# A change to a kernel

A Trainium2 kernel in raw Bass. Each change is traced through the code before it is run; then its result is given, and at the end why.

## The inputs

From the reference program:

~~~python
D_MODEL = 1024
BATCH = 1
SEQ = 1024
DEPTH = 2
DEC_BATCH = 1
DEC_SEQ = 32
PAST_LEN = 128
CHUNK = 64
N_MIXERS = 2
N_LAYERS_A = (DEPTH + 1) // 2
N_LAYERS_B = DEPTH // 2
A_HEADS = 16
A_HEAD_DIM = D_MODEL // A_HEADS
A_KV_HEADS = 4
A_GROUP = A_HEADS // A_KV_HEADS
IDX_HEADS = 8
IDX_DIM = 64
TOPK_MAX = 256
A_QBLOCK = CHUNK
A_Q_COLS = A_HEADS * A_HEAD_DIM
A_KV_COLS = A_KV_HEADS * A_HEAD_DIM
IDX_Q_COLS = IDX_HEADS * IDX_DIM
A_SPLITS = (A_Q_COLS, A_Q_COLS + A_KV_COLS, A_Q_COLS + 2 * A_KV_COLS,
            A_Q_COLS + 2 * A_KV_COLS + IDX_Q_COLS, A_Q_COLS + 2 * A_KV_COLS + IDX_Q_COLS + IDX_DIM)
A_IN_COLS = A_SPLITS[-1] + IDX_HEADS
IDX_SCALE = IDX_DIM ** -0.5 * IDX_HEADS ** -0.5
B_HEADS = 8
B_HEAD_DIM = D_MODEL // (2 * B_HEADS)
B_QBLOCK = 128
B_IN_COLS = 3 * B_HEADS * 2 * B_HEAD_DIM
D_FF = -(-8 * D_MODEL // (3 * 256)) * 256
PLE_DIM = 256
ALPHA = (2 * DEPTH) ** 0.25
BETA = (8 * DEPTH) ** -0.25
LN_EPS = 1e-5
_drawn_inputs = setup_inputs
def setup_inputs(seed: int = 0) -> dict:
    key = jax.random.key(seed)
    ks = jax.random.split(key, 24)
    n = jax.random.normal
    f32 = jnp.float32
    return {
        'x_prompt': n(ks[0], (BATCH, SEQ, D_MODEL), f32),
        'x_sample': n(ks[1], (DEC_BATCH, DEC_SEQ, D_MODEL), f32),
        'cache_a_k': n(ks[2], (N_LAYERS_A, DEC_BATCH, PAST_LEN, A_KV_HEADS, A_HEAD_DIM), f32),
        'cache_a_v': n(ks[3], (N_LAYERS_A, DEC_BATCH, PAST_LEN, A_KV_HEADS, A_HEAD_DIM), f32),
        'cache_a_kidx': n(ks[4], (N_LAYERS_A, DEC_BATCH, PAST_LEN, IDX_DIM), f32),
        'cache_b_k': n(ks[5], (N_LAYERS_B, DEC_BATCH, PAST_LEN, B_HEADS, 2 * B_HEAD_DIM), f32),
        'cache_b_v': n(ks[6], (N_LAYERS_B, DEC_BATCH, PAST_LEN, B_HEADS, 2 * B_HEAD_DIM), f32),
        'p_prompt': n(ks[7], (DEPTH, BATCH, SEQ, PLE_DIM), f32),
        'p_sample': n(ks[8], (DEPTH, DEC_BATCH, DEC_SEQ, PLE_DIM), f32),
        'a_w_in': n(ks[9], (N_LAYERS_A, D_MODEL, A_IN_COLS), f32) * D_MODEL ** -0.5,
        'a_w_out': n(ks[10], (N_LAYERS_A, A_Q_COLS, D_MODEL), f32) * (A_Q_COLS ** -0.5 * BETA),
        'b_w_in': n(ks[11], (N_LAYERS_B, D_MODEL, B_IN_COLS), f32) * D_MODEL ** -0.5,
        'b_lambda': n(ks[12], (N_LAYERS_B, 4, B_HEAD_DIM), f32) * 0.1,
        'b_subln': 1.0 + 0.02 * n(ks[13], (N_LAYERS_B, 2 * B_HEAD_DIM), f32),
        'b_w_out': n(ks[14], (N_LAYERS_B, 2 * B_HEADS * B_HEAD_DIM, D_MODEL), f32) * ((2 * B_HEADS * B_HEAD_DIM) ** -0.5 * BETA),
        'ffn_w13': n(ks[15], (DEPTH, D_MODEL, 2 * D_FF), f32) * D_MODEL ** -0.5,
        'ffn_w2': n(ks[16], (DEPTH, D_FF, D_MODEL), f32) * (D_FF ** -0.5 * BETA),
        'ple_w_proj': n(ks[17], (DEPTH, PLE_DIM, D_MODEL), f32) * (PLE_DIM ** -0.5 * BETA),
        'ple_w_gate': n(ks[18], (DEPTH, D_MODEL, D_MODEL), f32) * D_MODEL ** -0.5,
        'ln_gain': 1.0 + 0.02 * n(ks[19], (DEPTH, 2, D_MODEL), f32),
        'ln_bias': 0.02 * n(ks[20], (DEPTH, 2, D_MODEL), f32),
    }
def setup_inputs(seed=0):
    import zlib
    import numpy as np
    out = dict(_drawn_inputs(seed))
    spreads = {}
    factors = {}
    for name, (base, spread) in spreads.items():
        noise = np.random.default_rng([zlib.crc32(name.encode()), seed]).standard_normal(out[name].shape)
        drawn = base * np.exp(spread * noise) if base else spread * noise
        out[name] = __import__('jax').numpy.asarray(drawn.astype(out[name].dtype))
    for name, factor in factors.items():
        out[name] = (out[name] * factor).astype(out[name].dtype)
    return out
~~~

## The kernel

This version passes the check below. Parts that the changes do not touch are left out, as marked.

~~~python
import itertools
import math
from contextlib import ExitStack
import concourse.bass as bass
from concourse import mybir
ALU = mybir.AluOpType
ACT = mybir.ActivationFunctionType
F32 = mybir.dt.float32
F32R = mybir.dt.float32r
BF16, I16, I32 = mybir.dt.bfloat16, mybir.dt.int16, mybir.dt.int32
P = 128
D = 1024
KC = D // P
SEQ, NEW, PAST = 1024, 32, 128
TOK = SEQ + NEW
PIECES = 3
SLOTS = 6
TP = TOK // PIECES
QT = SEQ // P
SAMPLE = QT
CHUNK = 64
KV = 4
IDXH, IDXD = 8, 64
# ... lines 24 to 41 left out
QI0, KI0 = 1536, 2048
KEYCOLS = TOK + PAST
VBLK = QT + 2
VNEW, VCACHE = QT, QT + 1
# ... lines 46 to 49 left out
def logit_parts(tile):
    if tile == SAMPLE:
        return [(0, P, TOK), (P, NEW, SEQ)]
    L = keys_of(tile)
# ... lines 54 to 74 left out
def load_unit(c, sp, phase, i, u, parts, kc):
    s, n = turn(phase, i, u)
    sp.wait_ge(c.split[s], 2 * n + 2)
    for dst, src in parts:
        sp.dma_start(dst(c.w_raw[s][:, 0:kc]), src).then_inc(c.loaded[s], 32 // len(parts))
def whole(t):
# ... lines 81 to 95 left out
def piece_done(c, mm, t, sem, s):
    mm.then_inc(sem, 1) if t < PIECES - 1 else mm.then_inc(c.used[s], 1)
def await_piece(c, eng, phase, i, u, t, sem, before):
    if t < PIECES - 1:
        eng.wait_ge(sem, 2 * before + t + 1)
# ... lines 101 to 103 left out
def product(c, out, terms):
    last, n = None, 0
    for (wh, wl), (xh, xl) in terms:
        for w, x in ((wh, xh), (wh, xl), (wl, xh)):
            last = c.nc.tensor.matmul(out, w, x, start=(n == 0), stop=(n == 3 * len(terms) - 1))
            n += 1
    return last
def unit_product(c, out, s, kc, xh, xl, t, cols=P):
    return product(c, out, [((c.w_hi[s][:, k, 0:cols], c.w_lo[s][:, k, 0:cols]),
                             (xh[:, k, piece(t)], xl[:, k, piece(t)])) for k in range(kc)])
def piece(t):
    return slice(TP * t, TP * t + TP)
def bank(c, b, n=512):
    return c.psum[:, 512 * b:512 * b + n]
A_BLOCKS = {"keys": 19072, "vals": 28544, "v_col": 38944, "rows": 43168, "small": 47264, "shared": 47776}
def load_index(c):
# ... lines 120 to 126 left out
    qi = c.at("qi", [P, 4, TOK], F32, base)
    ki = c.at("ki", [P, KEYCOLS], F32, base + 16896)
    kw_nat = c.at("kiw_nat", [P, 9, 72], F32, base + 21632)
    cache = c.at("kidx_cache", [P, IDXD], F32, base + 24224)
    kw = c.at("kiw", [72, TOK], F32, A_BLOCKS["v_col"])
    c.qi, c.ki = qi, ki
    s_x = [c.sem(f"x_loaded{j}") for j in range(4)]
    s_par = c.sem("params_loaded")
    s_t, s_hi, s_lo = c.sem("x_transposed"), c.sem("x_hi_done"), c.sem("x_lo_done")
    s_c, s_l = c.sem("const_steps"), c.sem("lambda_steps")
    s_p, s_q, s_k = c.sem("idx_pieces"), c.sem("idx_queries_copied"), c.sem("idx_keys_copied")
    s_kw, s_nt, s_nat = c.sem("kiw_copied"), c.sem("kiw_transposed"), c.sem("kiw_nat_done")
    s_ca, s_out = c.sem("kidx_cache_loaded"), c.sem("kidx_stored")
# ... lines 140 to 145 stand in the diff
        return slice(P * t, P * t + rows(t))
    def half_bank(t, b):
        n = rows(t)
        return bank(c, RING[(2 * t + b) % 4], 4 * n).rearrange("p (k t) -> p k t", k=4)
    def sync(sp):
        def x_tile(t):
# ... lines 152 to 161 stand in the diff
        weights(0)
        for t in (3, 4, 5):
# ... lines 164 to 172 left out
        sp.dma_start(cache[:, :], c.dram["cache_a_kidx"][0, 0]).then_inc(s_ca, 16)
        for u in (2, 3, 4):
            weights(u)
        for x in (0, 1):
            load_unit(c, sp, "attnA", 0, x, [(whole, w[:, :, 1024 + P * x:1024 + P * x + P])], KC)
        sp.wait_ge(s_nat, 3)
        sp.dma_start(c.dram["new_a_kidx_prompt"][0, 0].rearrange("(t p) d -> p t d", p=P),
                     kw_nat[:, 0:QT, 0:IDXD]).then_inc(s_out, 16)
        sp.dma_start(c.dram["new_a_kidx_sample"][0, 0], kw_nat[0:NEW, QT, 0:IDXD]).then_inc(s_out, 16)
    def pool(g):
        nc.gpsimd.memset(c.zeros[:, :], 0.0).then_inc(s_c, 1)
        nc.gpsimd.memset(c.ident[:, :], 0.0).then_inc(s_c, 1)
# ... lines 185 to 192 left out
        for u in range(5):
            split_unit(c, g, "index", 0, u, KC)
    def tensor(pe):
        def turn_x(t):
            n = rows(t)
            pe.wait_ge(s_x[GROUP[t]], 16 * GROUP.count(GROUP[t]))
            for b in (0, 1):
                if t >= 2:
                    pe.wait_ge(s_lo, 2 * t + b - 3)
                for k in range(4):
                    mm = nc.tensor.transpose(half_bank(t, b)[:, k], nat[0:n, t, P * (4 * b + k):P * (4 * b + k) + P],
                                             c.ident[0:n, 0:n])
                mm.then_inc(s_t, 1)
        def project(u, t):
            s = unit_ready(c, pe, "index", 0, u)
            if u == 0:
                pe.wait_ge(s_lo, (6, 12, 18)[t])
# ... lines 210 to 217 stand in the diff
        pe.wait_ge(s_c, 4)
        for t in range(4):
            turn_x(t)
        project(0, 0)
        turn_x(4)
        turn_x(5)
        project(0, 1)
# ... lines 225 to 246 stand in the diff
                act.wait_ge(s_t, 2 * t + b + 1)
# ... lines 248 to 257 stand in the diff
        for t in (6, 7, 8):
# ... lines 259 to 271 stand in the diff
        for x in range(8):
            for m in (0, 1):
                head = 4 * (2 * (x // 4) + m) + x % 4
                nc.vector.memset(c.q_scale[64 * m:64 * m + 64, x:x + 1], -0.125 * 2.0 ** ((head + 1) / 2))
        for t in range(9):
            for b in (0, 1):
                v.wait_ge(s_hi, 2 * t + b + 1)
                nc.vector.tensor_tensor(c.x_lo[:, 4 * b:4 * b + 4, tokens(t)], half_bank(t, b),
                                        c.x_hi[:, 4 * b:4 * b + 4, tokens(t)].bitcast(F32), ALU.subtract).then_inc(s_lo, 1)
        v.wait_ge(s_c, 5)
        nc.vector.scalar_tensor_tensor(out=c.dist[:, :], in0=c.dist[:, :], scalar=-1.0, in1=c.dist[:, :],
                                       op0=ALU.mult, op1=ALU.max).then_inc(s_c, 1)
        v.wait_ge(s_par, 80)
        for m in (0, 1):
            nc.vector.tensor_tensor_reduce(lamp[:, :], lam[:, P * m:P * m + 64], lam[:, P * m + 64:P * m + P],
                                           1.0, 0.0, ALU.mult, ALU.add, lsum[:, m:m + 1]).then_inc(s_l, 1)
# ... lines 288 to 291 left out
        nc.vector.tensor_scalar(c.rms_gain[:, :], c.params[:, 64:65], 1.0 - LAMBDA_INIT, None,
                                ALU.mult).then_inc(s_lo, 1)
        for t in range(PIECES):
            v.wait_ge(s_kw, t + 1)
            for m in (0, 1):
                nc.vector.tensor_copy(ki[64 * m:64 * m + 64, piece(t)], kw[0:64, piece(t)]).then_inc(s_k, 1)
        v.wait_ge(s_nt, 3)
        nc.vector.tensor_copy(kw_nat[:, 0:7, :], bank(c, 6, 504).rearrange("p (t n) -> p t n", n=72)).then_inc(s_nat, 1)
        nc.vector.tensor_copy(kw_nat[:, 7, :], bank(c, 7, 72)).then_inc(s_nat, 1)
        nc.vector.tensor_copy(kw_nat[0:NEW, 8, :], c.psum[0:NEW, 512 * 7 + 72:512 * 7 + 144]).then_inc(s_nat, 1)
        v.wait_ge(s_nat, 3)
        nc.vector.tensor_scalar(c.idx_w[:, 0:QT, :], kw_nat[:, 0:QT, 64:72], IDX_SCALE, None, ALU.mult).then_inc(s_nat, 1)
        nc.vector.tensor_scalar(c.idx_w[0:NEW, QT, :], kw_nat[0:NEW, QT, 64:72], IDX_SCALE, None,
                                ALU.mult).then_inc(s_nat, 1)
        v.wait_ge(s_l, 3)
        nc.vector.tensor_tensor(c.neg_lam[:, :], lsum[:, 3:4], lsum[:, 2:3], ALU.subtract).then_inc(s_l, 1)
# ... lines 308 to 315 stand in the diff
        sp.wait_ge(s_nt, 3)
        sp.wait_ge(s_k, 8)
        sp.wait_ge(s_l, 4)
    def constants_set(v):
        v.wait_ge(s_c, 6)
        v.wait_ge(s_nat, 5)
    c.keys_ready, c.banks_read, c.inputs_read, c.constants_set = keys_ready, banks_read, inputs_read, constants_set
    c.kidx_stored = lambda eng: eng.wait_ge(s_out, 32)
    return sync, pool, tensor, scalar, vector
def mixer_a(c):
    nc = c.nc
    name = "attnA"
    keys = c.at("keysA", [P, 2, KEYCOLS], F32, A_BLOCKS["keys"])
    vals = c.at("valsA", [P, VBLK, KV, 65], F32, A_BLOCKS["vals"])
    v_col = c.at("v_colA", [P, TOK], F32, A_BLOCKS["v_col"])
# ... lines 331 to 344 left out
    bits = level[:, :].bitcast(I32)
    bound = c.psum[:, 512:518]
# ... lines 347 to 353 stand in the diff
    queries = c.o_col
    S = lambda n: c.sem(n + "A")
    s_dot, s_relu, s_acc, s_top = c.sem("dots"), c.sem("relu_done"), c.sem("scores_added"), c.sem("top_steps")
    s_level, s_signs, s_flip, s_mask = S("level_set"), S("signs_counted"), S("scores_flipped"), S("mask_steps")
    s_piece, s_drained, s_rt, s_rows = S("pieces"), S("pieces_read"), S("rows_transposed"), S("rows_read")
    s_ones, s_cache, s_kout, s_vout = S("ones_set"), S("cache_loaded"), [S("k_rows_stored0"), S("k_rows_stored1")], S("v_rows_stored")
    s_logit, s_read, s_exp = S("logits"), S("logits_read"), S("exp_done")
    s_tr, s_cpa, s_cpv, s_pv = S("probs_transposed"), S("probsT_act"), S("probsT_dve"), S("outputs")
# ... lines 362 to 368 left out
    subs = [(n, t, part) for n in range(12) for t in range(PIECES) for part in range(3)]
    cells = [(t, ch, part) for t in (7, 6, 5, 4, 3, 2, SAMPLE) for ch in range(4)
# ... lines 371 to 378 stand in the diff
    ranked = list(range(2, QT))
    slope = lambda c2, m, h: 2.0 ** (-(4 * (2 * c2 + m) + h + 1) / 2)
# ... lines 381 to 384 left out
        at = P * (QT - 1 - t) if t < QT else SEQ - 2 * P
# ... lines 386 to 388 left out
    def key_parts(t):
        if t == SAMPLE:
            return [(0, P, TOK), (P, NEW, SEQ)]
        L = keys_of(t)
# ... lines 393 to 395 left out
    def cell_keys(x):
        t, _, part = cells[x]
        if t == SAMPLE:
            return PAST + NEW, [(0, P, TOK), (P, NEW, SEQ)]
# ... lines 400 to 406 stand in the diff
        c2, j, i = p // 4, p // 2 % 2, p % 2
        return t, c2, j, i
# ... lines 409 to 411 left out
    def turns(g):
        gs = groups(g // 8)
        return [(m, j) for m in (0, 1) for j in range(len(gs))]
    turns_before, act_before, dve_before = [0], [0], [0]
    for g in range(STEPS):
        n = len(turns(g))
# ... lines 418 to 423 stand in the diff
        return (range(0, 4), range(4, 8), (QT,))[r]
    def sync(sp):
        def weights(n):
# ... lines 427 to 432 left out
            else:
                at = (1024 if kind == "K" else 1280) + P * x
                parts = [(whole, w[:, :, at:at + P])]
            load_unit(c, sp, name, *unit(n), parts, KC)
        def k_out(x, r):
            k = 3 * x + r
            sp.wait_ge(s_rows, row_order.index((x, r)) + 1)
# ... lines 440 to 467 left out
            split_unit(c, g, name, *unit(n), KC)
    def tensor(pe):
# ... lines 470 to 477 stand in the diff
                    rows = slice(64 * m, 64 * m + 64)
                    mm = nc.tensor.matmul(cell_bank(x, m, n, a, size), c.qi[rows, ch, q:q + n],
                                          c.ki[rows, key:key + size], start=True, stop=True)
                    if a == parts[-1][0]:
                        mm.then_inc(s_dot, 1)
# ... lines 483 to 491 stand in the diff
                mm = nc.tensor.matmul(o, x[s][:, k, :], y[:, k, piece(t)], start=(j == 0), stop=(j == 23))
            if part == 2:
                piece_done(c, mm, t, s_piece, s)
            if (n, t, part) in ROWS_AFTER:
                turn_rows(*ROWS_AFTER[(n, t, part)])
        def turn_rows(n, r):
            k = row_order.index((n, r))
            kind, x = UNITS[n]
            pe.wait_ge(s_drained, 3 * n + (2, 3, 3)[r])
# ... lines 501 to 503 left out
            for j, t in enumerate(row_tiles(r)):
                cols = height(t)
                src = keys[:, x, P * t:P * t + cols] if kind == "K" else v_col[:, P * t:P * t + cols]
# ... lines 507 to 511 left out
        def logits(g):
# ... lines 513 to 517 left out
            for a, size, key in parts:
                for m in (0, 1):
                    rows = slice(64 * m, 64 * m + 64)
                    mm = nc.tensor.matmul(c.psum[0:n, 1024 * m + a:1024 * m + a + size],
                                          queries[rows, 4 * c2 + 2 * i + j, q:q + n], keys[rows, c2, key:key + size],
                                          start=True, stop=True)
                    if a == parts[-1][0]:
                        mm.then_inc(s_logit, 1)
# ... lines 526 to 535 stand in the diff
                                         c.ident[0:n, 0:n])
            mm.then_inc(s_tr, 1)
        def multiply(g, k):
            t, c2, jj, i = heads(g)
            n = height(t)
            m, j = turns(g)[k]
# ... lines 542 to 550 left out
            for x, blk in enumerate(gs[j]):
                size = NEW if blk == VNEW else P
                mm = nc.tensor.matmul(c.psum[0:n, at:at + 65], pt[0:size, k, x, 0:n], vals[0:size, blk, 2 * c2 + m, :],
                                      start=(j == 0 and x == 0), stop=(j == len(gs) - 1 and x == len(gs[j]) - 1))
            mm.then_inc(s_pv, 1)
        def turn_outputs(grp):
            t = grp // 4
            n = height(t)
            pe.wait_ge(s_norm, grp + 1)
            for m in (0, 1):
                mm = nc.tensor.transpose(bank(c, 6 + grp % 2)[:, P * m:P * m + n],
                                         o_nat[0:n, grp % 2, m].rearrange("p i d -> p (i d)"), c.ident[0:n, 0:n])
            mm.then_inc(s_ot, 1)
        c.keys_ready(pe)
        for x in range(len(cells)):
            dots(x)
            if x == min(sub_after):
# ... lines 568 to 584 stand in the diff
                    turn_over(g - 2, k + 2)
            if g >= 4 and g % 2 == 0:
                turn_outputs((g - 4) // 2)
    def scalar(act):
        def drain(n, t):
# ... lines 590 to 596 stand in the diff
                ins = nc.scalar.activation(v_col[:, piece(t)], src, ACT.Copy)
            else:
                c2, h = x // 4, x % 4
                ins = nc.scalar.activation(queries[:, 4 * c2 + 2 * (h % 2) + h // 2, piece(t)], src, ACT.Copy,
                                           scale=c.q_scale[:, x:x + 1])
            ins.then_inc(s_drained, 1)
        def rows(n, r):
            kind, x = UNITS[n]
            k = row_order.index((n, r))
# ... lines 606 to 619 left out
            else:
                ins = nc.scalar.activation(vals[0:NEW, VNEW, 2 * x:2 * x + 2, 0:64],
                                           b[0:NEW, 0:P].rearrange("p (h d) -> p h d", h=2), ACT.Copy)
            ins.then_inc(s_rows, 1)
        def after(sub):
            n, t, part = sub
            if part == 2:
                drain(n, t)
            if sub in ROWS_AFTER:
                rows(*ROWS_AFTER[sub])
# ... lines 630 to 633 left out
            nc.scalar.activation(prob[0:n, sl, m, 0:L], prob[0:n, sl, m, 0:L], ACT.Exp,
                                 bias=lowest[0:n, 2 * sl + m:2 * sl + m + 1], scale=-1.0).then_inc(s_exp, 1)
        def copy_turned(g, k):
# ... lines 637 to 642 stand in the diff
                nc.scalar.activation(pt[0:NEW, k, 1, 0:NEW], b[0:NEW, 1, 0:NEW], ACT.Copy).then_inc(s_cpa, 1)
            else:
                e = len(groups(t)[j])
                nc.scalar.activation(pt[:, k, 0:e, :], b[:, 0:e], ACT.Copy).then_inc(s_cpa, 1)
        def take_output(grp):
# ... lines 648 to 651 left out
            src = bank(c, 6 + grp % 2, 2 * P).rearrange("p (m q) -> p m q", m=2)[:, :, 0:n]
            dst = c.o_col[:, 4 * c2:4 * c2 + 4, P * t:P * t + n].rearrange("p (m j) q -> p m j q", j=2)[:, :, j]
            nc.scalar.activation(dst, src, ACT.Copy).then_inc(s_oe, 1)
# ... lines 655 to 664 stand in the diff
        act.wait_ge(s_flip, 1)
# ... lines 666 to 671 stand in the diff
        for b in range(31):
            act.wait_ge(s_level, b + 1)
# ... lines 674 to 678 left out
            for sub in in_pass(b):
                after(sub)
        for g in range(STEPS + 3):
            n = len(turns(g - 2)) if 2 <= g < STEPS + 2 else 0
# ... lines 683 to 687 left out
                copy_turned(g - 2, 2)
            if g < STEPS:
# ... lines 690 to 695 stand in the diff
        for t in (0, 1):
            nc.vector.tensor_copy(score(t), dist_of(t)).then_inc(s_top, 1)
# ... lines 698 to 701 left out
        for x, (t, ch, part) in enumerate(cells):
            n, L, size = height(t), keys_of(t), cell_keys(x)[0]
            sums = score(t)[:, 512 * part:512 * part + size]
            for m in (0, 1):
                h = 2 * ch + m
                if m == 0:
# ... lines 708 to 717 stand in the diff
                nc.vector.memset(score(t)[0:64, L - CHUNK:L], BARRED).then_inc(s_flip if t == ON_ACT[0] else s_top, 1)
                done += t != ON_ACT[0]
# ... lines 720 to 735 left out
        nc.vector.tensor_scalar(sign[:, :], above[:, :], 2.0, -1.0, ALU.mult, ALU.add).then_inc(s_flip, 1)
# ... lines 737 to 745 left out
        for t in ON_DVE:
            nc.vector.tensor_scalar(score(t), score(t), sign[:, t - 2:t - 1], None, ALU.mult).then_inc(s_top, 1)
        done += ND
        v.wait_ge(s_top, done)
        v.sem_inc(s_level, 1)
        for b in range(31):
# ... lines 752 to 760 left out
            nc.vector.tensor_scalar(level_bits[:, :], missed[:, :], 0.0, float(2 ** bit), ALU.is_lt,
                                    ALU.mult).then_inc(s_top, 1)
            v.wait_ge(s_top, done + 2)
            nc.vector.scalar_tensor_tensor(out=bits, in0=level_bits[:, :], scalar=2 ** bit // 2, in1=bits,
                                           op0=ALU.bitwise_or, op1=ALU.bitwise_xor).then_inc(s_level, 1)
            done += 2
            v.wait_ge(s_level, b + 2)
        nc.vector.tensor_scalar(level[:, ND:6], level[:, ND:6], -1.0, None, ALU.mult).then_inc(s_top, 1)
        v.wait_ge(s_top, done + 1)
        nc.vector.scalar_tensor_tensor(out=level[:, :], in0=level[:, :], scalar=TINY, in1=level[:, :], op0=ALU.is_ge,
                                       op1=ALU.mult).then_inc(s_mask, 1)
# ... lines 772 to 774 left out
        def settle():
# ... lines 776 to 778 left out
            nc.vector.tensor_scalar(above[:, a], level[:, a], 1.25 * 2.0 ** -24, None, ALU.mult).then_inc(s_mask, 1)
# ... lines 780 to 792 left out
            nc.vector.tensor_tensor(above[:, a], above[:, a], missed[:, a], ALU.mult).then_inc(s_mask, 1)
# ... lines 794 to 797 left out
        def masking(t):
# ... lines 799 to 803 left out
            nc.vector.tensor_scalar(y, y, level[:, j:j + 1], sign[:, j:j + 1], ALU.subtract, ALU.mult).then_inc(s_mask, 1)
# ... lines 805 to 821 left out
            nc.vector.scalar_tensor_tensor(out=tied, in0=order, scalar=count[:, j:j + 1], in1=tied, op0=ALU.is_gt,
                                           op1=ALU.mult).then_inc(s_mask, 1)
# ... lines 824 to 835 left out
        def mask_sample():
# ... lines 837 to 846 left out
            nc.vector.tensor_scalar(y, y, TAKEN_BELOW, BIG, ALU.is_ge, ALU.mult).then_inc(s_mask, 1)
# ... lines 848 to 852 left out
        def read_logits(g, m):
# ... lines 854 to 856 left out
            nc.vector.tensor_tensor_reduce(prob[0:n, sl, m, 0:L], c.psum[0:n, 1024 * m:1024 * m + L], score(t),
                                           slope(c2, m, 2 * j + i), -LOWEST, ALU.add, ALU.min,
                                           lowest[0:n, 2 * sl + m:2 * sl + m + 1]).then_inc(s_read, 1)
        def copy_turned(g, k):
# ... lines 861 to 866 stand in the diff
                nc.vector.tensor_copy(pt[0:NEW, k, 1, 0:NEW], b[0:NEW, 1, 0:NEW]).then_inc(s_cpv, 1)
            else:
                e = len(groups(t)[j])
                nc.vector.tensor_copy(pt[:, k, 0:e, :], b[:, 0:e]).then_inc(s_cpv, 1)
        def scale_outputs(grp):
            n = height(grp // 4)
            v.wait_ge(s_pv, turns_before[2 * grp + 2])
# ... lines 874 to 877 left out
            nc.vector.tensor_tensor(o_nat[0:n, grp % 2].rearrange("p m i d -> p (m i) d"), o[:, :, 0:64],
                                    inv.to_broadcast([n, 4, 64]), ALU.mult).then_inc(s_norm, 1)
        c.kidx_stored(v)
# ... lines 881 to 910 left out
def attention_b(c):
    nc = c.nc
    at = 0
# ... lines 914 to 931 left out
    late = c.late
    assert at <= SAMPLE_OUT
    assert c.base + at <= c.end, (c.base + at, c.end)
    S = lambda n: c.sem(n + "B")
    s_piece, s_col, s_hi, s_drained = S("pieces"), S("columns_copied"), S("pieces_hi"), S("pieces_read")
# ... lines 937 to 945 left out
    V, K, Q = 0, 1, 2
# ... lines 947 to 962 left out
    def piece_bank(h, u, t):
        return ROWS if h == 0 and u == K else MAIN
# ... lines 965 to 983 left out
        at = ((2 * D, D, 0)[u]) + P * h
# ... lines 985 to 1019 left out
    def tensor(pe):
        def first_bank_read(u, t):
# ... lines 1022 to 1027 left out
            elif u == K:
                pe.wait_ge(s_drained, t)
            elif t == 0:
                pe.wait_ge(s_col, columns_to(0, V, 2))
            else:
                pe.wait_ge(s_drained, 3 + t)
        def bank_read(h, n):
            if n < 3:
                pe.wait_ge(s_col, 6 * h + n + 1)
            else:
                pe.wait_ge(s_drained, 6 * h + n - 2)
        def project(h, u, t):
            s = unit_ready(c, pe, name, *unit(h, u))
            n = 3 * u + t
            b = piece_bank(h, u, t)
            if h == 0:
                first_bank_read(u, t)
            elif n == 0:
                bank_read(h - 1, 8)
            else:
                bank_read(h, n - 1)
            if h == 0:
                late.x_ready(pe, (3, 6, 9)[t])
            last = unit_product(c, bank(c, b, TP), s, KC, c.x_hi, c.x_lo, t)
            piece_done(c, last, t, s_piece, s)
        def turn_rows(h, r):
# ... lines 1054 to 1059 left out
            else:
                pe.wait_ge(s_drained, 3)
# ... lines 1062 to 1074 left out
        def logits(g):
            h, t = divmod(g, 9)
            q, hb = first_query(t), h % 2
            pe.wait_ge(s_drained, 6 * h + (4 if t < 2 else 5 if t < 5 else 6))
# ... lines 1079 to 1150 left out
    def scalar(act):
        def project(h, u, t):
            piece_ready(act, h, u, t)
            src = bank(c, piece_bank(h, u, t), TP)
            if u == V:
                nc.scalar.activation(col[:, piece(t)], src, ACT.Copy).then_inc(s_col, 1)
            elif u == K:
                nc.scalar.activation(k_hi[:, h % 2, piece(t)], src, ACT.Copy).then_inc(s_hi, 1)
                nc.scalar.activation(column(h, u)[:, piece(t)], src, ACT.Copy).then_inc(s_col, 1)
            else:
                if h == 0 and t == 0:
                    late.rows_stored(act)
                nc.scalar.activation(q_hi[:, piece(t)], src, ACT.Copy, scale=-0.125 / slope(h)).then_inc(s_hi, 1)
        def rows(h, r):
# ... lines 1165 to 1170 left out
            if r < 2:
                nc.scalar.activation(vals[:, h % 2, 4 * r:4 * r + 4, :], b.rearrange("p (t d) -> p t d", t=4),
                                     ACT.Copy).then_inc(s_rows, 1)
            else:
                nc.scalar.activation(vals[0:NEW, h % 2, VNEW, :], b[0:NEW, 0:P], ACT.Copy).then_inc(s_rows, 1)
# ... lines 1176 to 1180 left out
        def copy_turned(g):
# ... lines 1182 to 1184 left out
            for j, gr in enumerate(groups(t)):
                act.wait_ge(s_tr, groups_before[g] + j + 1)
                b = bank(c, 4 + j).rearrange("p (x q) -> p x q", x=4)
                if t == SAMPLE:
                    nc.scalar.activation(pt[:, 0, 0, :], b[:, 0], ACT.Copy)
                    nc.scalar.activation(pt[0:NEW, 0, 1, :], b[0:NEW, 1], ACT.Copy).then_inc(s_pt, 1)
                else:
                    nc.scalar.activation(pt[:, j, 0:len(gr), :], b[:, 0:len(gr)], ACT.Copy).then_inc(s_pt, 1)
# ... lines 1193 to 1198 left out
        def take_output(g):
# ... lines 1200 to 1202 left out
            src = bank(c, 4)[P - n:P, 0:P]
# ... lines 1204 to 1243 left out
    def vector(v):
        def project(h, u, t):
            if u == V:
                return
            v.wait_ge(s_hi, 6 * h + 3 * (u - 1) + t + 1)
            src = bank(c, piece_bank(h, u, t), TP)
            if u == K:
                v.wait_ge(s_col, columns_to(h, K, t))
                nc.vector.tensor_tensor(k_lo[:, h % 2, piece(t)], src, k_hi[:, h % 2, piece(t)].bitcast(F32),
                                        ALU.subtract).then_inc(s_drained, 1)
            else:
                nc.vector.scalar_tensor_tensor(out=q_lo[:, piece(t)], in0=src, scalar=-0.125 / slope(h),
                                               in1=q_hi[:, piece(t)].bitcast(F32), op0=ALU.mult,
                                               op1=ALU.subtract).then_inc(s_drained, 1)
        def rows(h, r):
# ... lines 1259 to 1267 left out
            else:
                nc.vector.tensor_copy(k_hi[:, h % 2, TOK:KEYCOLS], b[:, P:2 * P]).then_inc(s_chi, 1)
# ... lines 1270 to 1342 left out
def out_norm(c, kind):
# ... lines 1344 to 1355 left out
    part, mv, coef = c.at("ln_part" + kind, [P, 2, 6], F32, 77824), c.at("ln_mv" + kind, [P, 2], F32, 77888), \
        c.at("ln_coef" + kind, [P, 4], F32, 77920)
    S = lambda n: c.shared_sem("out_" + n)
# ... lines 1359 to 1381 left out
    def sync(sp):
# ... lines 1383 to 1395 left out
        for t in range(T):
# ... lines 1397 to 1400 left out
            if A:
                src = c.x_rows[P * t:P * t + P, :] if t < QT else c.dram["x_sample"][0]
            else:
                src = resid[tokens(t), :]
# ... lines 1405 to 1596 left out
def ffn_norm(c, layer):
# ... lines 1598 to 1607 left out
    part = c.at("ln_part" + tag, [P, 2, 2, 6], F32, 84224)
    mv, coef = c.at("ln_mv" + tag, [P, 2, 2], F32, 84352), c.at("ln_coef" + tag, [P, 2, 4], F32, 84384)
    S = lambda n: c.shared_sem("ffn_" + n)
    s_pn, s_pt, s_ph, s_pl = S("p_loaded"), S("p_transposed"), S("p_hi_done"), S("p_lo_done")
    s_gp, s_sg, s_pp, s_t, s_acc = S("gate_pieces"), S("gate_done"), S("ple_pieces"), S("gated"), S("ple_added")
# ... lines 1613 to 1618 left out
    N = lambda n: c.shared_sem("norm_" + n)
# ... lines 1620 to 1622 left out
    s_out = [N(f"x_rows_stored{j}") for j in range(3)]
# ... lines 1624 to 1634 left out
    L = PAIRS - 1
    G_BANK, U_BANK, D_BANKS = 6, 7, (2, 3, 7)
    BANKS = (6, 7, 2, 3, 4, 5, 0, 1)
    def at(b, n=512):
        return bank(c, BANKS[b], n)
# ... lines 1640 to 1659 left out
        before = (None, 0, 1, 2, 3, None, 4, 5, 6)[t]
# ... lines 1661 to 1731 left out
        late = c.late = Core()
        late.turn, late.back, late.stats, late.root, late.coefs = turn_rows, turn_back, stats, root, coefs
        late.normal, late.gained, late.high, late.low, late.rows_stored = normal, gained, high, low, rows_stored
        late.outputs_summed = lambda eng: eng.wait_ge(s_da, added(2, KC - 1))
        late.rows_scaled = lambda eng: eng.wait_ge(s_x, b_x + T)
        late.gate_read = lambda eng: eng.wait_ge(s_si, b_si + 3 + last_count(1, 2))
        late.x_ready = lambda eng, n: eng.wait_ge(s_lo, n)
# ... lines 1739 to 1804 left out
    def tensor(pe):
# ... lines 1806 to 1858 left out
        with pe.Fori(0, L) as i:
            for j in (0, 1):
                s = unit_ready(c, pe, fn, i, 2 * j)
                for t in range(PIECES):
# ... lines 1863 to 1865 left out
                    last = unit_product(c, at(t, TP), s, KC, c.x_hi, c.x_lo, t)
                    piece_done(c, last, t, s_g, s)
                s = unit_ready(c, pe, fn, i, 2 * j + 1)
                for t in range(PIECES):
# ... lines 1870 to 1874 left out
                    last = unit_product(c, at(3 + t, TP), s, KC, c.x_hi, c.x_lo, t)
# ... lines 1876 to 2174 left out
def program(nc, drams):
    with ExitStack() as ctx:
# ... lines 2177 to 2179 left out
        c.sem = lambda n: ctx.enter_context(nc.semaphore(n))
# ... lines 2181 to 2186 left out
        def sb(n, shape, dt=F32):
            return ctx.enter_context(nc.sbuf_tensor(n, shape, dt))
        c.x_rows = c.dram["x_prompt"].rearrange("b t d -> (b t) d")
        c.psum = ctx.enter_context(nc.psum_tensor("psum", [P, 8 * 512], F32))
        c.x_hi, c.x_lo = sb("x_hi", [P, KC, TOK], F32R), sb("x_lo", [P, KC, TOK], F32R)
        c.o_col = sb("o_col", [P, KC, TOK])
# ... lines 2193 to 2195 left out
        c.zeros, c.ident = sb("zeros", [P, 1]), sb("ident", [P, P])
# ... lines 2197 to 2203 left out
        c.at = lambda n, shape, dt, off: nc.alloc_sbuf_tensor_at(n, shape, dt, offset=c.base + off)
# ... lines 2205 to 2278 left out
~~~

## The check

Each version is built for the chip and then run in the instruction-level simulator with its race detector on. The run must end, and the outputs must be finite and agree with the reference within bounds. A version can fail by a data race, a semaphore race, a deadlock, NaN or inf, wrong values, a read of memory that it has not written, or a refusal by the build. The simulator fills memory that was never written with NaN and refuses most reads of bytes that still belong to an earlier tile.

## Change 1, to the kernel above

~~~diff
--- before.py
+++ after.py
@@ -140,6 +140,8 @@
     w = c.dram["a_w_in"][0].rearrange("(k p) n -> p k n", p=P)
     GROUP = (0, 1, 1, 2, 2, 2, 3, 3, 3)
     RING = (4, 5, 6, 7)
+    KIW = 3
+    query_unit = lambda u: u - (u > KIW)
     def rows(t):
         return P if t < QT else NEW
     def tokens(t):
@@ -152,10 +154,11 @@
             src = c.x_rows[tokens(t), :] if t < QT else c.dram["x_sample"][0]
             sp.dma_start(nat[0:rows(t), t], src).then_inc(s_x[GROUP[t]], 16)
         def weights(u):
-            if u < 4:
-                load_unit(c, sp, "index", 0, u, [(whole, w[:, :, QI0 + P * u:QI0 + P * u + P])], KC)
-            else:
-                load_unit(c, sp, "index", 0, 4, [(lambda t: t[:, :, 0:72], w[:, :, KI0:KI0 + 72])], KC)
+            if u != KIW:
+                at = QI0 + P * query_unit(u)
+                load_unit(c, sp, "index", 0, u, [(whole, w[:, :, at:at + P])], KC)
+            else:
+                load_unit(c, sp, "index", 0, u, [(lambda t: t[:, :, 0:72], w[:, :, KI0:KI0 + 72])], KC)
         x_tile(0)
         x_tile(1)
         x_tile(2)
@@ -210,8 +213,8 @@
             elif u >= 2:
                 pe.wait_ge(s_q, 3 * (u - 2) + t + 1)
             b = 3 * (u % 2) + t
-            last = unit_product(c, bank(c, b, TP) if u < 4 else c.psum[0:72, 512 * b:512 * b + TP], s, KC,
-                                c.x_hi, c.x_lo, t, P if u < 4 else 72)
+            n = P if u != KIW else 72
+            last = unit_product(c, c.psum[0:n, 512 * b:512 * b + TP], s, KC, c.x_hi, c.x_lo, t, n)
             piece_done(c, last, t, s_p, s)
         for s in range(SLOTS):
             pe.sem_inc(c.used[s], 1)
@@ -225,22 +228,25 @@
         for t in (6, 7, 8):
             turn_x(t)
         project(0, 2)
-        for u in range(1, 5):
+        for u in range(1, KIW + 1):
             for t in range(PIECES):
                 project(u, t)
+        project(4, 0)
         pe.wait_ge(s_par, 80)
         nc.tensor.transpose(bank(c, 6)[:, 0:66], par[:, :], c.ident[0:66, 0:66]).then_inc(s_t, 1)
         pe.wait_ge(s_ca, 16)
-        pe.wait_ge(s_q, 12)
-        nc.tensor.transpose(c.psum[0:64, 512 * 3:512 * 3 + P], cache[:, :], c.ident[:, :]).then_inc(s_nt, 1)
+        nc.tensor.transpose(c.psum[0:64, 512 * 7 + 256:512 * 7 + 256 + P], cache[:, :], c.ident[:, :]).then_inc(s_nt, 1)
+        project(4, 1)
         pe.wait_ge(s_kw, 3)
         pe.wait_ge(s_lo, 19)
+        pe.wait_ge(s_k, 2)
         for t in range(9):
             b, at = (6, t) if t < 7 else (7, t - 7)
             q, n = P * t, P if t < QT else NEW
             mm = nc.tensor.transpose(bank(c, b)[0:n, 72 * at:72 * at + 72], kw[:, q:q + n], c.ident[0:72, 0:72])
             if t in (6, 8):
                 mm.then_inc(s_nt, 1)
+        project(4, 2)
     def scalar(act):
         def x_high(t):
             for b in (0, 1):
@@ -248,10 +254,11 @@
                 nc.scalar.activation(c.x_hi[:, 4 * b:4 * b + 4, tokens(t)], half_bank(t, b), ACT.Copy).then_inc(s_hi, 1)
         def drain(u, t):
             await_piece(c, act, "index", 0, u, t, s_p, u)
-            if u < 4:
-                nc.scalar.activation(qi[:, u, piece(t)], bank(c, 3 * (u % 2) + t, TP), ACT.Copy).then_inc(s_q, 1)
-            else:
-                nc.scalar.activation(kw[:, piece(t)], c.psum[0:72, 512 * t:512 * t + TP], ACT.Copy).then_inc(s_kw, 1)
+            b = 3 * (u % 2) + t
+            if u != KIW:
+                nc.scalar.activation(qi[:, query_unit(u), piece(t)], bank(c, b, TP), ACT.Copy).then_inc(s_q, 1)
+            else:
+                nc.scalar.activation(kw[:, piece(t)], c.psum[0:72, 512 * b:512 * b + TP], ACT.Copy).then_inc(s_kw, 1)
         for t in range(6):
             x_high(t)
         drain(0, 0)
@@ -259,13 +266,16 @@
             x_high(t)
         drain(0, 1)
         drain(0, 2)
-        for u in range(1, 5):
+        for u in range(1, KIW + 1):
             for t in range(PIECES):
                 drain(u, t)
+        drain(4, 0)
         act.wait_ge(s_nt, 1)
         for m in (0, 1):
-            nc.scalar.activation(ki[64 * m:64 * m + 64, TOK:KEYCOLS], c.psum[0:64, 512 * 3:512 * 3 + P],
+            nc.scalar.activation(ki[64 * m:64 * m + 64, TOK:KEYCOLS], c.psum[0:64, 512 * 7 + 256:512 * 7 + 256 + P],
                                  ACT.Copy).then_inc(s_k, 1)
+        drain(4, 1)
+        drain(4, 2)
         act.wait_ge(s_l, 2)
         nc.scalar.activation(lsum[:, 2:4], lsum[:, 0:2], ACT.Exp).then_inc(s_l, 1)
     def vector(v):
@@ -308,8 +318,8 @@
         v.wait_ge(s_l, 4)
         nc.vector.tensor_scalar(c.neg_lam[:, :], c.neg_lam[:, :], -LAMBDA_INIT, None, ALU.add).then_inc(s_l, 1)
     def keys_ready(pe):
+        pe.wait_ge(s_k, 8)
         pe.wait_ge(s_q, 12)
-        pe.wait_ge(s_k, 8)
     def banks_read(pe):
         pe.wait_ge(s_nat, 3)
     def inputs_read(sp):
@@ -347,7 +357,8 @@
     level_bits = c.psum[:, 520:526].bitcast(I32)
     assert small <= A_BLOCKS["shared"]
     sh = A_BLOCKS["shared"]
-    relu = [c.at(f"relu{j}", [P, 2, 512], F32, sh + 24480 + 4096 * j) for j in (0, 1)]
+    o_flat = c.o_col[:, :, :].rearrange("p k t -> p (k t)")
+    relu = [o_flat[:, 5 * TOK + 1024 * j:5 * TOK + 1024 * j + 1024].rearrange("p (m k) -> p m k", m=2) for j in range(3)]
     junk = {t: c.at(f"junk{t}", [P, keys_of(t)], BF16, sh + 2048 * (t - 2)) for t in range(2, QT)}
     prob = c.at("probA", [P, 3, 2, SEQ], F32, sh)
     pt = c.at("ptA", [P, 4, 4, P], F32, sh + 24576)
@@ -371,8 +382,17 @@
              for part in range(2 if 4 <= t < SAMPLE else 1)]
     sub_after = {x: n for n, x in enumerate((*range(1, 32, 3), *range(32, len(cells), 2)))}
     FIRST = len(sub_after)
-    LEFT = len(subs) - FIRST
-    in_pass = lambda b: subs[FIRST + LEFT * b // 31:FIRST + LEFT * (b + 1) // 31]
+    BESIDE = (2, 2, 2, 1, 1, 1)
+    LEFT = len(subs) - FIRST - sum(BESIDE)
+    late = subs[FIRST + LEFT:]
+    beside = lambda g: late[sum(BESIDE[:g]):sum(BESIDE[:g + 1])]
+    EARLY = -(-FIRST // 3)
+    bank_of = [6 if q < EARLY else (4, 5, 6)[(q - EARLY) % 3] if q < 33 else (1, 3, 1)[q - 33] for q in range(36)]
+    reader_of = [max([p + 1 for p in range(q) if bank_of[p] == bank_of[q]], default=0) for q in range(36)]
+    piece_bank = lambda q: bank(c, bank_of[q], TP)
+    BETWEEN = 3
+    between = subs[FIRST:FIRST + BETWEEN]
+    in_pass = lambda b: subs[FIRST + BETWEEN + (LEFT - BETWEEN) * b // 31:FIRST + BETWEEN + (LEFT - BETWEEN) * (b + 1) // 31]
     ON_ACT = (6, 7)
     ON_DVE = (2, 3, 4, 5)
     NA, ND = len(ON_ACT), len(ON_DVE)
@@ -400,7 +420,7 @@
         size = min(512, keys_of(t) - 512 * part)
         return size, [(0, size, 512 * part)]
     def cell_bank(x, m, n, a, size):
-        at = 512 * (2 * (x % 2) + m) + a
+        at = 512 * (2 * (x % 3) + m) + a
         return c.psum[0:n, at:at + size]
     def heads(g):
         t, p = divmod(g, 8)
@@ -418,6 +438,8 @@
         turns_before.append(turns_before[-1] + n)
         act_before.append(act_before[-1] + n // 2)
         dve_before.append(dve_before[-1] + n // 2)
+    def buffer_read(g, k):
+        return turns_before[g - 1] + min(k + 1, len(turns(g - 1))) if g else 0
     def unit(n):
         return n // 2, n % 2
     def row_tiles(r):
@@ -470,8 +492,8 @@
         def dots(x):
             t, ch, part = cells[x]
             q, n = P * t, height(t)
-            if x >= 2:
-                pe.wait_ge(s_relu, x - 1)
+            if x >= 3:
+                pe.wait_ge(s_relu, x - 2)
             parts = cell_keys(x)[1]
             for a, size, key in parts:
                 for m in (0, 1):
@@ -483,9 +505,13 @@
         def project(n, t, part):
             s = unit_ready(c, pe, name, *unit(n))
             q = 3 * n + t
-            if part == 0 and q >= 3:
-                pe.wait_ge(s_drained, q - 2)
-            o = bank(c, 4 + q % 3, TP)
+            if part == 0 and q == 33:
+                pe.wait_ge(s_level, 32)
+            if part == 0 and q == EARLY:
+                pe.wait_ge(s_relu, len(cells))
+            if part == 0 and reader_of[q]:
+                pe.wait_ge(s_drained, reader_of[q])
+            o = piece_bank(q)
             terms = [(x, y, k) for k in range(KC) for x, y in ((c.w_hi, c.x_hi), (c.w_hi, c.x_lo), (c.w_lo, c.x_hi))]
             for j in range(8 * part, 8 * part + 8):
                 x, y, k = terms[j]
@@ -526,10 +552,7 @@
         def turn_over(g, k):
             t, n = g // 8, height(g // 8)
             m, j = turns(g)[k]
-            seq = turns_before[g] + k
             pe.wait_ge(s_exp, 2 * g + m + 1)
-            if seq >= 2:
-                pe.wait_ge(s_pv, seq - 1)
             for x, blk in enumerate(groups(t)[j]):
                 key, size = P * (4 * j + x), NEW if blk == VNEW else P
                 mm = nc.tensor.transpose(bank(c, 4 + k % 2)[0:size, P * x:P * x + n], prob[0:n, g % 3, m, key:key + size],
@@ -568,17 +591,21 @@
                 c.banks_read(pe)
             if x in sub_after:
                 project(*subs[sub_after[x]])
-        for sub in subs[FIRST:]:
+        for sub in subs[FIRST:FIRST + LEFT]:
             project(*sub)
-        pe.wait_ge(s_drained, 36)
+        pe.wait_ge(s_drained, 33)
         pe.wait_ge(s_rows, 12)
         pe.wait_ge(s_ones, 1)
         for g in range(STEPS + 3):
             n = len(turns(g - 2)) if 2 <= g < STEPS + 2 else 0
             for k in range(min(2, n)):
                 turn_over(g - 2, k)
+            if g == 7:
+                pe.wait_ge(s_drained, 36)
             if g < STEPS:
                 logits(g)
+            for sub in beside(g):
+                project(*sub)
             for k in range(n):
                 multiply(g - 2, k)
                 if k + 2 < n:
@@ -590,7 +617,7 @@
             kind, x = UNITS[n]
             q = 3 * n + t
             await_piece(c, act, name, *unit(n), t, s_piece, n)
-            src = bank(c, 4 + q % 3, TP)
+            src = piece_bank(q)
             if kind == "K":
                 ins = nc.scalar.activation(keys[:, x, piece(t)], src, ACT.Copy)
             elif kind == "V":
@@ -637,6 +664,8 @@
             t = g // 8
             m, j = turns(g)[k]
             act.wait_ge(s_tr, turns_before[g] + k + 1)
+            if g:
+                act.wait_ge(s_pv, buffer_read(g, k))
             b = bank(c, 4 + k % 2).rearrange("p (x q) -> p x q", x=4)
             if t == SAMPLE:
                 nc.scalar.activation(pt[:, k, 0, 0:NEW], b[:, 0, 0:NEW], ACT.Copy)
@@ -655,10 +684,10 @@
         for x, (t, ch, part) in enumerate(cells):
             n, size = height(t), cell_keys(x)[0]
             act.wait_ge(s_dot, 2 * x + 2)
-            if x >= 2:
-                act.wait_ge(s_acc, 2 * x - 2)
+            if x >= 3:
+                act.wait_ge(s_acc, 2 * x - 4)
             src = cell_bank(x, 0, n, 0, 1024).rearrange("p (m k) -> p m k", m=2)
-            nc.scalar.activation(relu[x % 2][0:n, :, 0:size], src[:, :, 0:size], ACT.Relu).then_inc(s_relu, 1)
+            nc.scalar.activation(relu[x % 3][0:n, :, 0:size], src[:, :, 0:size], ACT.Relu).then_inc(s_relu, 1)
             if x in sub_after:
                 after(subs[sub_after[x]])
         act.wait_ge(s_acc, 2 * len(cells))
@@ -666,6 +695,8 @@
         for t in ON_ACT:
             nc.scalar.activation(junk[t][:, :], score(t), ACT.Sign,
                                  accum_out=count[:, t - 2:t - 1]).then_inc(s_signs, 1)
+        for sub in between:
+            after(sub)
         act.wait_ge(s_flip, 2)
         for t in ON_ACT:
             nc.scalar.activation(score(t), score(t), ACT.Copy, scale=sign[:, t - 2:t - 1]).then_inc(s_signs, 1)
@@ -690,6 +721,8 @@
                 exps(g, 0)
             if g >= 4 and g % 2 == 0:
                 take_output((g - 4) // 2)
+            for sub in beside(g):
+                after(sub)
     def vector(v):
         c.constants_set(v)
         nc.vector.memset(vals[:, :, :, 64:65], 1.0).then_inc(s_ones, 1)
@@ -708,10 +741,10 @@
                     v.wait_ge(s_relu, x + 1)
                 weight = c.idx_w[0:n, t, h:h + 1]
                 if h == 0:
-                    nc.vector.tensor_scalar(sums, relu[x % 2][0:n, 0, 0:size], weight, None, ALU.mult).then_inc(s_acc, 1)
+                    nc.vector.tensor_scalar(sums, relu[x % 3][0:n, 0, 0:size], weight, None, ALU.mult).then_inc(s_acc, 1)
                 else:
                     v.wait_ge(s_acc, 2 * x + m - (2 if m == 0 and parts_of(t) == 2 else 0))
-                    nc.vector.scalar_tensor_tensor(out=sums, in0=relu[x % 2][0:n, m, 0:size], scalar=weight, in1=sums,
+                    nc.vector.scalar_tensor_tensor(out=sums, in0=relu[x % 3][0:n, m, 0:size], scalar=weight, in1=sums,
                                                    op0=ALU.mult, op1=ALU.add).then_inc(s_acc, 1)
             if ch == 3 and part == parts_of(t) - 1 and t < QT:
                 v.wait_ge(s_acc, 2 * x + 2)
@@ -861,6 +894,8 @@
             t = g // 8
             m, j = turns(g)[k]
             v.wait_ge(s_tr, turns_before[g] + k + 1)
+            if g:
+                v.wait_ge(s_pv, buffer_read(g, k))
             b = bank(c, 4 + k % 2).rearrange("p (x q) -> p x q", x=4)
             if t == SAMPLE:
                 nc.vector.tensor_copy(pt[:, k, 0, 0:NEW], b[:, 0, 0:NEW])
~~~

### Trace

1. The diff in order.
- `KIW = 3`, `query_unit`: the 72-column key/weight unit becomes index unit 3, and query block 3 becomes unit 4.
- `weights(u)`, `project`, `drain`: slot order and output banks `3 * (u % 2) + t` follow.
- PE index tail: `project(4, 0..2)` is spread among the transposes. The cache transpose moves from bank 3 to bank 7 columns 256:384, and `pe.wait_ge(s_k, 2)` is new.
- ACT index tail: `ki` cache copies read bank 7 after `drain(4, 0)`.
- `keys_ready`: two waits swapped.
- `relu`: three buffers inside `c.o_col`.
- `BESIDE`, `late`, `EARLY`, `bank_of`, `reader_of`, `between`: projection pieces get new banks and times.
- `cell_bank`: `x % 3`, banks 0 to 5, with waits at distance 3.
- `buffer_read`: the `s_pv` wait moves from PE `turn_over` to ACT and DVE `copy_turned`.
- Late pieces run beside attention steps 0 to 5, with `s_drained` 33 and 36.

2. Index unit order. Unit 3 writes `c.psum[0:72, 512 * b...]` with b = 3, 4, 5. Its wait `3 * (u - 2) + t + 1` is 4, 5, 6, which are unit 1's query copies out of the same banks. Unit 4 writes banks 0, 1, 2 behind `s_q` 7, 8, 9, unit 2's copies. `s_q` comes only from ACT: units 0, 1, 2 and 4 give 12, which is the value `keys_ready` waits for. `s_p` still rises by two per unit, so `2 * before + t + 1` fits. The order of units agrees across loader, PE and ACT.

3. Is there a cycle in the tail? PE runs units 1 to 3, `project(4,0)`, the params transpose, the cache transpose, `project(4,1)`, then waits `s_kw >= 3`. ACT does all three `kw` drains before `drain(4,0)`, and `drain(4,0)` needs only `project(4,0)`. ACT then needs `s_nt >= 1`, which the cache transpose gives before any PE wait on ACT's key copies. `drain(4,2)` follows both. No cycle.

4. Bank 7 is shared now. The cache transpose fills columns 256:384 on partitions 0:64. ACT reads them in `nc.scalar.activation(ki[64 * m:64 * m + 64, TOK:KEYCOLS], c.psum[0:64, 512 * 7 + 256:...` and increments `s_k` twice. PE later writes bank 7 with the transposes for t = 7 (columns 0:72) and t = 8 (72:144). The columns are disjoint, but the Trainium skill's PSUM page states that two engines on one bank and quadrant at once collide even at disjoint columns. ACT's two reads therefore have to be ordered before the t = 7 transpose. The only line meant for that is `pe.wait_ge(s_k, 2)`.

5. Who increments `s_k`? ACT does twice, as above. DVE also does: `nc.vector.tensor_copy(ki[64 * m:64 * m + 64, piece(t)], kw[0:64, piece(t)]).then_inc(s_k, 1)`, two per piece, six in all. The total of 8 is what `keys_ready` and `inputs_read` wait for, and a wait for the full total does not care who came first. A wait for 2 does.

6. Are DVE's increments forced behind ACT's? DVE waits `s_kw >= 1` for piece 0, and ACT gives that in `drain(3, 0)`, earlier in ACT's program than the cache copies. Before it, DVE has the `x_lo`, `dist`, lambda and `rms_gain` work, whose printed lines name `s_hi`, `s_c`, `s_par`. Lines 288-291 are left out; the printed PE line for parameters increments `s_t`, which at most ties DVE to PE's params transpose. No printed wait makes DVE follow `s_k` or anything ACT does after `drain(3, 2)`. So the first two increments of `s_k` can be DVE's for piece 0, or one from each engine, or both ACT's.

7. Does another wait order PE after ACT's copies? `pe.wait_ge(s_kw, 3)` covers `drain(3, 2)` only. `pe.wait_ge(s_lo, 19)` comes from DVE's copy of `c.params`, which precedes DVE's key copies. `project(4, 1)` waits `s_q` 8, from unit 2. `project(4, 0)` waits `s_q` 7. None is issued by ACT after its cache copies. The `unit_ready` body is left out, but unit 4's weights do not depend on them in any printed line. So with DVE at `s_k = 2` and ACT still on `drain(4, 0)` or its first cache copy, PE may go on and reach bank 7. The wait itself can be met by different increments, and beyond it PE's write and ACT's read are unordered.

8. The params transpose in bank 6 against the `kw_nat` transposes in bank 6: `s_lo` 19 covers its last reader as before. DVE's `kw_nat` reads wait `s_nt >= 3`, given by t = 6 and t = 8 in addition to the cache transpose. That count is one engine's and in order.

9. `relu` in `o_col`: 5 * 1152 = 5760, ending at 5760 + 3072 = 8832 of 9216 elements. `queries` is the same tensor. Cells number 32 + 8 + 4 = 44 and `sub_after` holds 11 + 6 = 17, so only q up to 5 (units 0 and 1) overlaps. Later pieces are drained after `act.wait_ge(s_acc, 2 * len(cells))`. The `UNITS` list is left out; a query unit among the first two is not shown. Dot banks: x waits `s_relu >= x - 2`, the read of cell x - 3, so reuse is ordered. ACT's `s_acc >= 2x - 4` covers cell x - 3's two sums.

10. Projection banks: EARLY = 6, so q 0 to 5 use bank 6, outside dot banks 0 to 5. q = 6 starts at sub 18, after the cells, and waits `s_relu` 44. LEFT = 108 - 17 - 9 = 82, so `late` starts at sub 99, q = 33. It uses bank 1 after `s_level` 32 (1 + 31), the last printed write of `bits`. Steps 0 to 5 have t = 0, where `1024 * m` logits for a 128-key tile stay in banks 0 and 2. Head 7 at g = 7 waits `s_drained` 36. These close.

11. `pt` reuse: copies at step g wait `turns_before[g-1] + min(k+1, n)`, the previous step's multiply of that slot, and PE issues that multiply before step g's. Closed.

12. Weighing: everything but the index tail holds on the printed lines. The fault is `pe.wait_ge(s_k, 2)`, a partial threshold on a semaphore that ACT and DVE both increment without mutual order. It is met first as the wait is judged; the bank 7 collision between PE's t = 7 transpose and ACT's reads is its consequence. In time, `project(4, 1)` probably hides wrong values, so the race detector is the likely reporter. The forecast is a semaphore race, with a data race on bank 7 as the second reading.

Verdict before the run: it fails with a semaphore race (chance of passing: 6 in 100).

### Result

The version failed with a semaphore race.

~~~text
SemaphoreRace: PE (I-1993) waits for semaphore $131 idx_keys_copied >= 2, which can be met by Activation (I-14433) (incremented it to 1), Activation (I-14434) (incremented it to 2) and also by DVE (I-17359) (incremented it to 3), DVE (I-17360) (incremented it to 4), DVE (I-17362) (incremented it to 5), DVE (I-17363) (incremented it to 6), DVE (I-17365) (incremented it to 7), DVE (I-17366) (incremented it to 8): on hardware the wait may pass after either.
~~~

## Trying a fix

Steps 5 to 7 found it: I-14433 and I-14434 are ACT's two cache-key copies, which `pe.wait_ge(s_k, 2)` means; the six from I-17359 to I-17366 are DVE's piece copies. A DVE wait for `s_k` 2 before its loop orders those six after the counted two.

~~~diff
--- before.py
+++ after.py
@@ -302,4 +302,5 @@
         nc.vector.tensor_scalar(c.rms_gain[:, :], c.params[:, 64:65], 1.0 - LAMBDA_INIT, None,
                                 ALU.mult).then_inc(s_lo, 1)
+        v.wait_ge(s_k, 2)
         for t in range(PIECES):
             v.wait_ge(s_kw, t + 1)
~~~

DVE cannot increment `s_k` before ACT's two copies, so both waits for 2 count only those, and the total stays 8. No cycle appears: ACT's copies need `project(4, 0)` and the cache transpose, and PE reaches both without DVE's key copies; `s_lo` 19 comes earlier in DVE's program. No space or semaphore is added. The remaining risk is a second fault in the new banks or `relu` buffers, partly behind left-out lines. Chance of passing: 86 in 100.

The patched version passed the check.

The pass confirms that the two waits for 2 now count only ACT's copies; the patched version was not run on a chip. The patch cures the fault with more order than needed: DVE's first key copies could overlap `drain(4, 0)` and ACT's cache copies, and that overlap is given up. A semaphore of ACT's own would have kept it. On the printed lines, no other wait for part of `s_k`'s total remains.

## Why change 1 failed

The rule: an increment that a wait for part of a semaphore's total does not count, and that could help to meet the wait instead, must be ordered after the wait or after the increments that it counts. DVE's six increments were ordered after neither. Before the change, every printed wait on `s_k` was for 8 = 2 + 6, which needs every increment, and the cache transpose used bank 3, so no partial count had to guard bank 7. On a chip, the bank 7 overlap of step 4 could do harm; it was not run, and `project(4, 1)` makes it unlikely but does not forbid it.

The trace in hindsight. The forecast was right, and by the real cause. Steps 4 to 7 decided it, and they hold. The recounts agree: 2 + 6 increments, 44 cells, 17 early subs, 82 left, late start at sub 99. Step 9's offsets are false: `TOK = SEQ + NEW` is 1056, not 1152, so the `relu` buffers run from 5280 to 8352 of 8448 elements; they still fit. What step 10 calls head 7 is attention step 7, which takes two heads, 11 and 15. Step 6 leaned partly on left-out DVE lines; the message, naming DVE's increments as alternatives, settles that doubt. Step 8 on bank 6 and step 9 on `UNITS` also rest on left-out lines; the patched version, which keeps both, shows no fault there in the simulator. The bank 7 collision named as second reading is a consequence that was not run. The patched version orders PE's t = 7 transpose after ACT's reads, because the wait for 2 can no longer be met by DVE.

To carry over. When a change adds a wait for part of a semaphore's total, list every engine that increments it: a full-total wait is safe with mixed incrementers; for a partial one, every increment that it does not count and that could help to meet it instead must be ordered after the wait or after the counted increments, or the counted ones need a semaphore of their own.
